# A change to a kernel

A Trainium2 kernel in raw Bass. Each change is traced through the code before it is run; then its result is given, and at the end why.

## The inputs

From the reference program:

~~~python
D_MODEL = 1024
BATCH = 1
SEQ = 512
DEPTH = 1
DEC_BATCH = 8
DEC_SEQ = 1
PAST_LEN = 2048
PAGE_SIZE = 128
MIX_WIDTH = D_MODEL
HEAD_DIM = 64
ATTN_WIDTH = MIX_WIDTH // 2
N_Q_HEADS = ATTN_WIDTH // HEAD_DIM
N_KV_HEADS = 2
GQA_GROUP = N_Q_HEADS // N_KV_HEADS
KV_WIDTH = N_KV_HEADS * HEAD_DIM
WINDOW = 128
GM_WIDTH = MIX_WIDTH - ATTN_WIDTH
GM_GROUPS = 4
GM_DIM = GM_WIDTH // GM_GROUPS
CHUNK = 128
D_FF = 2816
PLE_DIM = 256
IN_COLS = ATTN_WIDTH + 2 * KV_WIDTH + 2 * GM_WIDTH
SPLITS = (ATTN_WIDTH, ATTN_WIDTH + KV_WIDTH, ATTN_WIDTH + 2 * KV_WIDTH,
          ATTN_WIDTH + 2 * KV_WIDTH + GM_WIDTH)
RMS_EPS = 1e-6
LN_EPS = 1e-5
ATTN_SCALE = HEAD_DIM ** -0.5
kernel_name = "hymba_swa_sink_gmlp_macaron_step"
_drawn_inputs = setup_inputs
def setup_inputs(seed: int = 0) -> dict:
    key = jax.random.key(seed)
    ks = iter(jax.random.split(key, 40))
    f32 = jnp.float32
    L, D, F = DEPTH, D_MODEL, D_FF
    def nrm(shape, scale):
        return jax.random.normal(next(ks), shape, f32) * scale
    def gain(shape):
        return 1.0 + nrm(shape, 0.05)
    return {
        "x_prompt": nrm((BATCH, SEQ, D), 1.0),
        "x_sample": nrm((DEC_BATCH, DEC_SEQ, D), 1.0),
        "cache_k_win": nrm((L, DEC_BATCH, WINDOW, N_KV_HEADS, HEAD_DIM), 1.0),
        "cache_v_win": nrm((L, DEC_BATCH, WINDOW, N_KV_HEADS, HEAD_DIM), 1.0),
        "p_prompt": nrm((L, BATCH, SEQ, PLE_DIM), 1.0),
        "p_sample": nrm((L, DEC_BATCH, DEC_SEQ, PLE_DIM), 1.0),
        "g_ffn1": gain((L, D)),
        "w1_ffn1": nrm((L, D, F), D ** -0.5),
        "w3_ffn1": nrm((L, D, F), D ** -0.5),
        "w2_ffn1": nrm((L, F, D), F ** -0.5),
        "g_mix": gain((L, D)),
        "w_in": nrm((L, D, IN_COLS), D ** -0.5),
        "b_in": nrm((L, IN_COLS), 0.02),
        "attn_sinks": nrm((L, N_Q_HEADS), 0.5),
        "gm_ln_g": gain((L, GM_WIDTH)),
        "gm_ln_b": nrm((L, GM_WIDTH), 0.02),
        "gm_w_s": nrm((L, GM_GROUPS, CHUNK, CHUNK), CHUNK ** -0.5),
        "gm_b_s": 1.0 + nrm((L, GM_GROUPS, CHUNK), 0.1),
        "w_out": nrm((L, MIX_WIDTH, D), MIX_WIDTH ** -0.5),
        "b_out": nrm((L, D), 0.02),
        "g_ffn2": gain((L, D)),
        "w1_ffn2": nrm((L, D, F), D ** -0.5),
        "w3_ffn2": nrm((L, D, F), D ** -0.5),
        "w2_ffn2": nrm((L, F, D), F ** -0.5),
        "g_ple": gain((L, D)),
        "w_ple_gate": nrm((L, D, D), D ** -0.5),
        "w_ple_proj": nrm((L, PLE_DIM, D), PLE_DIM ** -0.5),
        "g_final": gain((D,)),
    }
def setup_inputs(seed=0):
    import zlib
    import numpy as np
    out = dict(_drawn_inputs(seed))
    spreads = {}
    factors = {'attn_sinks': 8.0, 'gm_ln_b': 2.855, 'b_out': 3.337, 'g_ffn2': 3.458, 'g_ple': 169.957}
    for name, (base, spread) in spreads.items():
        noise = np.random.default_rng([zlib.crc32(name.encode()), seed]).standard_normal(out[name].shape)
        drawn = base * np.exp(spread * noise) if base else spread * noise
        out[name] = __import__('jax').numpy.asarray(drawn.astype(out[name].dtype))
    for name, factor in factors.items():
        out[name] = (out[name] * factor).astype(out[name].dtype)
    return out
~~~

## The kernel

This version passes the check below. Parts that the changes do not touch are left out, as marked.

~~~python
import collections
from contextlib import ExitStack
import concourse.bass as bass
from concourse import mybir
F32 = mybir.dt.float32
F32R = mybir.dt.float32r
I32 = mybir.dt.int32
ALU = mybir.AluOpType
ACT = mybir.ActivationFunctionType
AX_X = mybir.AxisListType.X
P = 128
D, FF, PLE = 1024, 2816, 256
TP, TS = 512, 8
T = TP + TS
HALF = T // 2
NB = TP // P
KD, KF, KP = D // P, FF // P, PLE // P
HD, NQ, NKV, GQ = 64, 8, 2, 4
# ... lines 19 to 24 left out
GELU_K = 0.044715 ** 0.5
RSQRT_SEED = 1597463007.0
IN_ORDER = ("k", "v", "q0", "g0", "q1", "g1", "q2", "g2", "q3", "g3", "u0", "u1", "u2", "u3")
# ... lines 28 to 34 left out
C_BOUT, C_Q, C_K, C_V, C_U, C_G, C_FIN, C_LNG, C_LNB, N_COLS = 32, 40, 44, 45, 46, 50, 54, 62, 66, 70
Q = HALF
N_IN = 14
SLOT_CELL = (1, 3, 5, 8, 10, 12)
# ... lines 39 to 52 stand in the diff
CHUNKS = ((0, 1, 2), (3, 4, 5), (6, 7), (8, 9, 10))
GROUPS = ((0, 1), (2, 3, 4), (5, 6, 7))
LAST_GROUPS = ((0, 1, 2), (3, 4, 5), (6, 7))
N_STD = 8
N_UNIT = 18
UNIT_STEPS = ("w_sum13", "w_hi_a", "w_sum24", "w_hi_13", "w_lo_a", "w_hi_24", "w_lo_13", "w_hi_22", "w_lo_24",
              "w_lo_22")
def ffn_loads():
    loads = [("up", (0, 1, 2)), ("up", (3, 4, 5)), ("up", (6, 7))]
    chunk = 0
    for p in range(2, KF // 2):
        loads += [("unit", 2 * p - 4), ("unit", 2 * p - 3)]
        if p in (3, 6, 8, 10):
            loads += [("down", chunk, ms) for ms in (LAST_GROUPS if chunk == 3 else GROUPS)]
            chunk += 1
    return loads
def ffn_steps():
    loads = ffn_loads()
    steps = []
# ... lines 72 to 91 left out
    last = None
    for i, (kind, *arg) in enumerate(loads):
        ahead = prep(i + 1)
        if kind == "up":
            for n in arg[0]:
                steps.append(("up", n))
                steps += side[n]
            last = "std"
        elif kind == "unit":
            j, = arg
            p = 2 + j // 2
            first = j % 2 == 0
            if loads[i + 1][0] == "unit":
                q = [ahead[0:1], ahead[1:3], ahead[3:5], ahead[5:7], ahead[7:10]]
            else:
                q = [[], ahead[0:1], ahead[1:2], ahead[2:3], []]
            steps.append(("prod", j, 1))
# ... lines 109 to 127 stand in the diff
            elif j == 2:
                steps += [("h_hi", 1), ("h_lo", 1)]
# ... lines 130 to 138 stand in the diff
            first = ms[0] == 0
            j = loads[i - 1][1] if first else None
            p = None if j is None else 2 + j // 2
            n = len(ms)
# ... lines 143 to 154 stand in the diff
            else:
                for r, m in enumerate(ms):
                    steps += [("down", c, m)] + q[r] + [("x_add", c, m)]
                    if c == 3 and m in (4, 5):
                        steps.append(("p_turn", m - 4))
                    elif c == 3 and m == 6:
                        steps.append(("p_split",))
            last = "down"
# ... lines 163 to 167 left out
def weight_plan(steps):
    done, count = {}, 0
# ... lines 170 to 187 left out
    cell, slot, free, raw, index = {}, {}, {}, {}, {}
# ... lines 189 to 195 left out
        index[key] = len(index)
# ... lines 197 to 275 left out
    steps = []
# ... lines 277 to 286 left out
def hybrid_decoder_layer(nc, a, o):
    steps = mixer_steps()
    ffn = ffn_steps()
    done, cell, slot, free, raw, index = weight_plan(ffn)
    with ExitStack() as ctx:
        def sb(name, shape, dt=F32, scope=ctx):
            return scope.enter_context(nc.sbuf_tensor(name, shape, dt))
        def skip(scope, nbytes, name):
            sb(name, [P, nbytes // 4], scope=scope)
        def sem(name):
            return ctx.enter_context(nc.semaphore(name))
        x = sb("x", [P, KD, T])
        tt = sb("tt", [P, 3, T])
        ta, tb, tq = tt[:, 0, :], tt[:, 1, :], tt[:, 2, :]
# ... lines 301 to 312 left out
        W_CELL, XO = 512 * 4, 7 * 4 * Q * 4
        with ExitStack() as s:
            wh = sb("w_hi", [P, 14, 512], F32R, s)
            with ExitStack() as under:
                w_raw = sb("w_raw", [P, 14, 512], scope=under)
            wl = sb("w_lo", [P, 14, 512], F32R, s)
            w_a2 = sb("w_a2", [P, 2, 1024], scope=s)
            xo_hi = sb("xo_hi", [P, 7, 4, Q], F32R, s)
            with ExitStack() as under:
                xo_raw = sb("xo_raw", [P, 7, 4, Q], scope=under)
            xo_lo = sb("xo_lo", [P, 7, 4, Q], F32R, s)
            h_hi = sb("h_hi", [P, KD, T], F32R, s)
# ... lines 325 to 331 stand in the diff
            x_rows = sb("x_rows", [P, NB, D], scope=s)
            sq_rows = sb("sq_rows", [P, 2, D], scope=s)
            xs_rows = sb("xs_rows", [P, D], scope=s)
            rows = sb("rows", [N_COLS, P], scope=s)
# ... lines 336 to 396 left out
        ps = ctx.enter_context(nc.psum_tensor("ps", [P, 8, 512], F32))
        raw_in = [sem(f"raw_in{i}") for i in range(10)]
        w_hi_ready, w_lo_ready = sem("w_hi_ready"), sem("w_lo_ready")
        unit_done = sem("unit_done")
# ... lines 401 to 413 left out
        stat_summed, root_ready = sem("stat_summed"), sem("root_ready")
        stat_spread, rstd_ready = sem("stat_spread"), sem("rstd_ready")
        dve_step = sem("dve_step")
        a_ready, silu_ready = sem("a_ready"), sem("silu_ready")
# ... lines 418 to 424 stand in the diff
        xn_made, xo_summed = sem("xn_made"), sem("xo_summed")
        xo_hi_ready, xo_lo_ready = sem("xo_hi_ready"), sem("xo_lo_ready")
        mix_in = sem("mix_in")
        cache_in, ws_in = sem("cache_in"), sem("ws_in")
# ... lines 429 to 476 left out
        def w_cells(t, s, j, name, n=1):
            c = cell[("unit", s, j)] + CELL[name]
            return t[:, c:c + n, :].rearrange("p a c -> p (a c)")
        def xo_at(t, op):
            return t[:, op, :, :].rearrange("p k t -> p (k t)")
        def flat(ap):
            return ap.rearrange("p a t -> p (a t)")
# ... lines 484 to 498 left out
        def lo_wait(eng, key):
# ... lines 500 to 503 left out
            elif key in first_out:
                eng.wait_ge(out_lo, first_out.index(key) + 1)
            elif key in first_up:
                eng.wait_ge(up_lo, first_up.index(key) + 1)
            elif key in late_gates:
                eng.wait_ge(gate_lo, late_gates.index(key) + 1)
# ... lines 510 to 526 left out
        def _(sp_):
# ... lines 528 to 530 left out
            def load(key, src):
                slot_free(key)
                kn = src.shape[1]
                dst = w_at(w_raw, key).rearrange("p (k c) -> p k c", k=kn)
                sp_.dma_start(dst, src).then_inc(raw_in[slot[key]], 16)
            def load_unit(s, j):
# ... lines 537 to 544 left out
                for i, name in enumerate(("a11", "a12")):
                    slot_free((name, s, j))
                    lane = 6 + slot[("unit", s, j)] if i else 3 * slot[("unit", s, j)]
                    dst = w_cells(w_raw, s, j, name).rearrange("p (k c) -> p k c", k=4)
# ... lines 549 to 583 left out
            for u, name in enumerate(IN_ORDER):
                key = ("in", u)
                c0 = offset[name[0]] + (int(name[1]) * P if name[0] in "ug" else 0)
                if name[0] == "q":
                    j = int(name[1])
                    slot_free(key)
                    for c in range(NKV):
                        src = w_dram["w_in"][:, :, c * 256 + j * HD:c * 256 + (j + 1) * HD]
                        dst = w_at(w_raw, key).rearrange("p (k c d) -> p k c d", k=KD, c=NKV)[:, :, c, :]
                        sp_.dma_start(dst, src).then_inc(raw_in[slot[key]], 16)
# ... lines 594 to 596 left out
            for m in range(KD):
                key = ("out", m)
                slot_free(key)
                dst = w_at(w_raw, key).rearrange("p (k c) -> p k c", k=KD)
# ... lines 601 to 606 left out
            sp_.wait_ge(unit_done, done[("out", 0)])
            sp_.wait_ge(out_done, 16 * 8)
            load_ffn(1)
            sp_.wait_ge(unit_done, done[("prod", 1, N_UNIT - 1, 4)])
# ... lines 611 to 627 left out
        def _(act):
            def split_hi(key):
                act.wait_ge(raw_in[slot[key]], raw[key])
                nc.scalar.activation(w_at(wh, key), w_at(w_raw, key), ACT.Copy).then_inc(w_hi_ready, 1)
                if key in summed:
                    act.wait_ge(w_hi_ready, index[key] + 1)
                    nc.scalar.activation(w_at(wl, key), w_at(wh, key).bitcast(F32), ACT.Copy,
                                         scale=-1.0).then_inc(w_negated, 1)
            def x_hi(stat, m):
                act.wait_ge(sq_added, 9 * stat + m - 8)
                act.wait_ge(x_ready, 8 * stat + m - 7)
                nc.scalar.activation(xg[stat][0][:, m, :], x[:, m, :], ACT.Copy,
                                     scale=col(8 * stat + m)).then_inc(xg_hi_ready, 1)
                nc.scalar.activation(sq[:], x[:, m, :], ACT.Square).then_inc(sq_made, 1)
            def spread(stat):
                act.wait_ge(stat_spread, stat + 1)
                nc.scalar.activation(rstd[:, 0:TP], ps[:, 6, :], ACT.Copy).then_inc(rstd_ready, 1)
                nc.scalar.activation(rstd[:, TP:T], ps[:, 7, 8:8 + TS], ACT.Copy).then_inc(rstd_ready, 1)
            def ffn_stage(s):
                for kind, *arg in ffn:
                    if kind == "w":
                        split_hi(std_key(s, arg))
                    elif kind == "swi_a":
# ... lines 651 to 653 left out
                        else:
                            act.wait_ge(h_ready, 13 * s + f)
                        act.wait_ge(a_ready, 4 * s + f + 1)
                        nc.scalar.activation(tb, ta, ACT.Silu).then_inc(silu_ready, 1)
                    elif kind == "up" and arg[0] == 1:
                        spread(2 * s)
                    elif kind == "xo_hi":
                        i, = arg
                        op = XO_ORDER[i]
# ... lines 663 to 669 stand in the diff
                        j, = arg
                        half = slot[("unit", s, j)]
                        act.wait_ge(raw_in[3 * half], raw[("a11", s, j)])
                        act.wait_ge(raw_in[6 + half], raw[("a12", s, j)])
                        nc.scalar.activation(w_cells(wh, s, j, "a11", 2), w_cells(w_raw, s, j, "a11", 2),
                                             ACT.Copy).then_inc(unit_hi, 1)
                    elif kind == "w_hi_13":
                        j, = arg
                        act.wait_ge(w_summed, 4 * (N_UNIT * s + j) + 2)
                        nc.scalar.activation(w_cells(wh, s, j, "s1", 2), w_cells(w_raw, s, j, "s1", 2),
                                             ACT.Copy).then_inc(unit_hi, 1)
                    elif kind == "w_hi_24":
                        j, = arg
                        act.wait_ge(w_summed, 4 * (N_UNIT * s + j) + 4)
                        nc.scalar.activation(w_cells(wh, s, j, "s2", 2), w_cells(w_raw, s, j, "s2", 2),
                                             ACT.Copy).then_inc(unit_hi, 1)
                    elif kind == "w_hi_22":
                        j, = arg
                        g = N_UNIT * s + j
                        act.wait_ge(raw_in[8 + g % 2], raw[("a2", s, j)])
                        if free[("a22", s, j)]:
# ... lines 691 to 720 stand in the diff
                        if p < 2:
                            act.wait_ge(unit_done, done[("up", s, N_STD - 1)])
                            act.wait_ge(h_ready, 13 * s + 2 * p + 2)
                        else:
                            act.wait_ge(h_ready, 13 * s + 4 + p - 1)
                            if p >= 4:
                                c = (0, 0, 0, 1, 1, 1, 2)[p - 4]
                                act.wait_ge(unit_done, done[("down", s, c, KD - 1)])
                        nc.scalar.activation(flat(h_hi[:, k:k + 2, :]), flat(abuf[:, p % 2, :, :]),
                                             ACT.Copy).then_inc(h_hi_ready, 1)
                    elif kind == "x_add" and arg[0] == 3:
                        x_hi(2 * s + 1, arg[1])
                    elif kind == "p_split" and s:
                        act.wait_ge(p_ready, KP)
                        nc.scalar.activation(p_hi[:], p_t[:], ACT.Copy).then_inc(pple_hi, 1)
# ... lines 736 to 748 left out
            def x_copy(m):
                act.wait_ge(xg_lo_ready, m + 1)
                nc.scalar.activation(x[:, m, 0:TP], ps[:, X_BANK[m], :], ACT.Copy).then_inc(x_by_act, 1)
            def first_hi(m):
# ... lines 753 to 755 left out
                else:
                    act.wait_ge(x_by_dve, X_BY_DVE.index(m) + 2)
                    src = x[:, m, 0:TP]
                nc.scalar.activation(h_hi[:, m, 0:TP], src, ACT.Copy, scale=col(m)).then_inc(xg_hi_ready, 1)
# ... lines 760 to 776 left out
            act.wait_ge(unit_done, done[("down", 0, 3, KD - 1)])
# ... lines 778 to 785 left out
            ):
                act.dma_start(dst, src).then_inc(mix_in, 16)
# ... lines 788 to 796 left out
            for kind, *arg in steps:
# ... lines 798 to 805 left out
                elif kind == "cache_turn":
                    act.wait_ge(cache_turned, 1)
                    nc.scalar.activation(cache_k_t[:], ps[:, 4:6, :].rearrange("p a (b w) -> p (a b) w", w=W),
                                         ACT.Copy).then_inc(cache_taken, 1)
# ... lines 810 to 813 left out
                elif kind == "evac":
# ... lines 815 to 818 left out
                    if name[0] in "ug":
# ... lines 820 to 822 left out
                        nc.scalar.activation(tb, ta, ACT.Square, bias=cols_g[:, c:c + 1],
                                             scale=GELU_K).then_inc(gelu_sq, 1)
                        nc.scalar.activation(tq, ta, ACT.Identity, bias=col(c)).then_inc(z_done, 1)
                    else:
                        dst = {"q": q_t[:, j, :], "k": k_t[:], "v": v_t[:]}[name[0]]
# ... lines 828 to 831 left out
                elif kind == "g_turn":
                    g, bank = arg[0], 4
# ... lines 834 to 1029 left out
        def _(dve):
# ... lines 1031 to 1035 left out
            def rsqrt(stat=None):
                link(nc.vector.tensor_scalar(rs_i[:], var[:].bitcast(I32), 1, None, ALU.logical_shift_right))
                link(nc.vector.tensor_scalar(rs[:].bitcast(I32), rs_i[:], -1.0, RSQRT_SEED, ALU.mult, ALU.add))
                for i in range(3):
# ... lines 1040 to 1042 left out
                    step = nc.vector.scalar_tensor_tensor(out=rs[:], in0=rs_t[:], scalar=1.5, in1=rs[:], op0=ALU.add,
# ... lines 1044 to 1061 left out
            def x_lo(stat, m):
                dve.wait_ge(xg_hi_ready, 8 * stat + m + 1)
                nc.vector.scalar_tensor_tensor(out=xg[stat][1][:, m, :], in0=x[:, m, :], scalar=col(8 * stat + m),
                                               in1=xg[stat][0][:, m, :].bitcast(F32),
                                               op0=ALU.mult, op1=ALU.subtract).then_inc(xg_lo_ready, 1)
# ... lines 1067 to 1069 left out
            def ffn_stage(s):
                if s:
                    dve.wait_ge(out_done, 16 * 8)
                for kind, *arg in ffn:
                    if kind == "w" and arg[0] == "down":
                        key = std_key(s, arg)
                        dve.wait_ge(w_hi_ready, index[key] + 1)
                        nc.vector.tensor_tensor(w_at(wl, key), w_at(w_raw, key), w_at(wh, key).bitcast(F32),
                                                ALU.subtract).then_inc(down_lo, 1)
                    elif kind == "swi_a":
# ... lines 1080 to 1083 left out
                        else:
                            dve.wait_ge(silu_ready, 13 * s + f)
                        dve.wait_ge(unit_done, done[("up", s, 2 * f)])
                        nc.vector.tensor_tensor(halves(ta), pair(STD_PAIR[2 * f]), halves(rstd[:]),
                                                ALU.mult).then_inc(a_ready, 1)
                    elif kind == "swi_b":
                        f, = arg
                        n = 4 * s + f
                        if f:
                            dve.wait_ge(h_ready, 13 * s + f)
                        dve.wait_ge(unit_done, done[("up", s, 2 * f + 1)])
                        nc.vector.tensor_tensor(halves(tq), pair(STD_PAIR[2 * f + 1]), halves(rstd[:]),
                                                ALU.mult).then_inc(ab_ready, 1)
                        dve.wait_ge(silu_ready, 13 * s + f + 1)
                        dve.wait_ge(ab_ready, n + 1)
                        nc.vector.tensor_tensor(flat(abuf[:, f // 2, f % 2 * 2:f % 2 * 2 + 2, :]), tb, tq,
                                                ALU.mult).then_inc(h_ready, 1)
                    elif kind == "xn":
                        m, = arg
                        g_col = col(16 * s + m)
                        if m < 4:
                            nc.vector.scalar_tensor_tensor(
                                out=xo_raw[:, B11, m, :], in0=x[:, m, 0:HALF], scalar=g_col,
                                in1=rstd[:, 0:HALF], op0=ALU.mult, op1=ALU.mult)
                            nc.vector.scalar_tensor_tensor(
                                out=bbuf[:, m, :], in0=x[:, m, HALF:T], scalar=g_col,
                                in1=rstd[:, HALF:T], op0=ALU.mult, op1=ALU.mult).then_inc(xn_made, 1)
                        else:
                            nc.vector.scalar_tensor_tensor(
                                out=xo_raw[:, B21:B22 + 1, m - 4, :], in0=halves(x[:, m, :]),
                                scalar=g_col, in1=halves(rstd[:]), op0=ALU.mult, op1=ALU.mult).then_inc(xn_made, 1)
                    elif kind == "xsum":
# ... lines 1116 to 1132 stand in the diff
                        op = XO_ORDER[i]
                        dve.wait_ge(xo_hi_ready, 7 * s + i + 1)
                        nc.vector.tensor_tensor(xo_at(xo_lo, op), xo_at(xo_raw, op), xo_at(xo_hi, op).bitcast(F32),
                                                ALU.subtract).then_inc(xo_lo_ready, 1)
                    elif kind == "w_sum13":
                        j, = arg
                        g = N_UNIT * s + j
                        dve.wait_ge(raw_in[8 + g % 2], raw[("a2", s, j)])
                        cells_free = max(free[(name, s, j)] for name in ("s1", "s3", "s2", "s4"))
                        if cells_free:
                            dve.wait_ge(unit_done, cells_free)
# ... lines 1144 to 1163 stand in the diff
                        dve.wait_ge(unit_hi, 4 * g + 4)
                        nc.vector.tensor_tensor(w_cells(wl, s, j, "a22"), w_a2[:, g % 2, 512:1024],
                                                w_cells(wh, s, j, "a22").bitcast(F32),
                                                ALU.subtract).then_inc(unit_lo22, 1)
                    elif kind in ("w_lo_a", "w_lo_13", "w_lo_24"):
                        j, = arg
                        i = ("w_lo_a", "w_lo_13", "w_lo_24").index(kind)
                        name = ("a11", "s1", "s2")[i]
                        dve.wait_ge(unit_hi, 4 * (N_UNIT * s + j) + i + 1)
                        if i == 0:
                            dve.wait_ge(w_summed, 4 * (N_UNIT * s + j) + 4)
                        nc.vector.tensor_tensor(w_cells(wl, s, j, name, 2), w_cells(w_raw, s, j, name, 2),
# ... lines 1176 to 1209 stand in the diff
                        k = 2 * p % KD
                        dve.wait_ge(h_hi_ready, 11 * s + p + 1)
                        nc.vector.tensor_tensor(flat(h_lo[:, k:k + 2, :]), flat(abuf[:, p % 2, :, :]),
                                                flat(h_hi[:, k:k + 2, :]).bitcast(F32),
                                                ALU.subtract).then_inc(h_lo_ready, 1)
                    elif kind == "x_add":
                        c, m = arg
                        dve.wait_ge(unit_done, done[("down", s, c, m)])
                        if c:
                            dve.wait_ge(x_added, 24 * s + 8 * c)
                        nc.vector.scalar_tensor_tensor(out=halves(x[:, m, :]), in0=banks(*down_banks(c, m)), scalar=0.5,
                                                       in1=halves(x[:, m, :]), op0=ALU.mult,
                                                       op1=ALU.add).then_inc(x_ready if c == 3 else x_added, 1)
# ... lines 1223 to 1228 left out
                    elif kind == "p_split" and s:
                        dve.wait_ge(pple_hi, 1)
                        nc.vector.tensor_tensor(p_lo[:], p_t[:], p_hi[:].bitcast(F32), ALU.subtract).then_inc(pple_lo, 1)
# ... lines 1232 to 1234 left out
            def first_x_lo(m):
# ... lines 1236 to 1240 left out
                nc.vector.scalar_tensor_tensor(out=h_lo[:, m, 0:TP], in0=src, scalar=col(m),
                                               in1=h_hi[:, m, 0:TP].bitcast(F32), op0=ALU.mult,
                                               op1=ALU.subtract).then_inc(xg_lo_ready, 1)
# ... lines 1244 to 1249 left out
            def first_lo(n):
                key = first_up[n]
                dve.wait_ge(w_hi_ready, index[key] + 1)
                nc.vector.tensor_tensor(w_at(wl, key), w_at(w_raw, key), w_at(wh, key).bitcast(F32),
                                        ALU.subtract).then_inc(up_lo, 1)
# ... lines 1255 to 1292 left out
            for kind, *arg in steps:
                if (kind, *arg) in low_steps:
                    key = first_out[low_steps.index((kind, *arg))]
                    dve.wait_ge(w_hi_ready, index[key] + 1)
                    nc.vector.tensor_tensor(w_at(wl, key), w_at(w_raw, key), w_at(wh, key).bitcast(F32),
                                            ALU.subtract).then_inc(out_lo, 1)
# ... lines 1299 to 1325 left out
                elif kind == "soft":
                    i = arg[0]
                    j, bp, c0 = i // 2, i % 2, 16 * (i % 2)
                    dst = probs[:, bp]
# ... lines 1330 to 1524 left out
            def last_root(part, i):
# ... lines 1526 to 1529 left out
                step = nc.vector.scalar_tensor_tensor(out=rs[:, c], in0=rs_t[:, c], scalar=1.5, in1=rs[:, c], op0=ALU.add,
# ... lines 1531 to 1539 left out
            for i, (m, h) in enumerate(LAST_HALVES):
# ... lines 1541 to 1546 left out
                else:
                    dve.wait_ge(unit_done, done[("gate", m)])
                nc.vector.tensor_tensor(ta[:, t], ps[:, 2 * (m % 3) + h, 0:n], rstd[:, t], ALU.mult).then_inc(z_ready, 1)
# ... lines 1550 to 1572 left out
        def _(pe):
# ... lines 1574 to 1582 left out
            def unit(key, src, p, ready=None, between=()):
# ... lines 1584 to 1591 left out
                ins.then_inc(unit_done, 1)
# ... lines 1593 to 1602 left out
            def turn(dst, src, n=P):
                return pe.transpose(dst, src, ident[0:n, 0:n])
# ... lines 1605 to 1608 left out
            def product(s, j, r):
                g = N_UNIT * s + j
                name, op, bank, first = PRODUCT[r]
                b = 3 * UNIT_SIDE[j] + bank
                if name == "a22":
                    pe.wait_ge(unit_lo22, g + 1)
                else:
# ... lines 1616 to 1642 stand in the diff
                        ins = pe.matmul(ps[:, b, 0:Q], w[:, c, k * P:(k + 1) * P], m_[:, op, k, :],
                                        start=(first and k == 0 and n == 0), stop=(k == 3 and n == 2), skip_group_check=True)
                ins.then_inc(unit_done, 1)
            def down(s, c, m, part=None):
                key = ("down", s, c, m)
                g0 = N_UNIT * s
                if part != 1:
                    lo_wait(pe, key)
                    if c == 3:
# ... lines 1652 to 1665 stand in the diff
                            if c == 0:
                                pe.wait_ge(ab_ready, 4 * s + 4)
# ... lines 1668 to 1675 stand in the diff
                kn = 2 * len(pairs)
                ks = {None: range(kn), 0: range(4), 1: range(4, kn)}[part]
                bank, step = down_banks(c, m)
                for k in ks:
                    if m == 0 and k % 2 == 0:
                        pe.wait_ge(h_lo_ready, 11 * s + pairs[k // 2] + 1)
                    ins = k_step(key, k, (h_hi, h_lo), (2 * pairs[0] + k) % KD, bank, step, k == 0, k == kn - 1)
                if part != 0:
                    ins.then_inc(unit_done, 1)
# ... lines 1685 to 1760 left out
            for kind, *arg in steps:
# ... lines 1762 to 1813 left out
                elif kind == "g_turn":
                    g = arg[0]
                    bank = 4
# ... lines 1817 to 2026 left out
    arrays, ins, outs = {}, {}, {}
# ... lines 2028 to 2030 left out
        ins[name] = nc.dram_tensor(f"in_{name}_dram", arr.shape, _mybir.dt.from_np(arr.dtype),
                                   kind="ExternalInput").ap()
# ... lines 2033 to 2037 left out
~~~

## The check

Each version is built for the chip and then run in the instruction-level simulator with its race detector on. The run must end, and the outputs must be finite and agree with the reference within bounds. A version can fail by a data race, a semaphore race, a deadlock, NaN or inf, wrong values, a read of memory that it has not written, or a refusal by the build. The simulator fills memory that was never written with NaN and refuses most reads of bytes that still belong to an earlier tile.

## Change 1, to the kernel above

~~~diff
--- before.py
+++ after.py
@@ -39,14 +39,14 @@
 MIX_SLOTS = (3, 2, 0, 1)
 LAST_SLOTS = (5, 0, 1, 2, 3, 4)
 CELL = {"a22": 0, "a11": 1, "a12": 2, "s1": 3, "s3": 4, "s2": 5, "s4": 6}
-B11, B21, B22, U1, T3, U2, T4 = range(7)
+B11, B21, B22, T1, T3, T2, T4 = range(7)
 X_BANK = (2, 3, 4, 5, 6, 4, 5, 7)
 X_DIRECT = (0, 1, 4, 5, 6, 7)
 X_BY_DVE = (2, 3)
 X_BY_ACT = (0, 1, 7, 4, 5, 6)
-XO_ORDER = (B11, U1, U2, B21, B22, T3, T4)
-PRODUCT = {1: ("a11", B11, 0, True), 5: ("s1", U1, 2, True), 4: ("a22", T4, 0, False), 6: ("s2", U2, 0, False),
-           2: ("a12", B21, 1, True), 3: ("s4", B22, 2, False), 7: ("s3", T3, 0, False)}
+XO_ORDER = (B11, T1, T2, B21, B22, T3, T4)
+PRODUCT = {1: ("a11", B11, 2, True), 5: ("s1", T1, 0, True), 4: ("a22", T4, 2, False), 6: ("s2", T2, 2, False),
+           2: ("a12", B21, 1, False), 3: ("s4", B22, 0, False), 7: ("s3", T3, 2, False)}
 UNIT_SIDE = (1, 0, 1, 0, 0, 1, 0, 1, 0, 1, 1, 0, 1, 0, 0, 1, 0, 1)
 STD_PAIR = (0, 1, 2, 0, 1, 2, 0, 3)
 LAST_DOWN_BANKS = ((6, 1), (0, 1), (2, 2), (6, 1), (0, 1), (2, 1), (0, 1), (2, 1))
@@ -109,19 +109,19 @@
             if last == "std":
                 steps += [("h_hi", 0), ("xo_lo", 6)]
             elif last == "unit":
-                steps.append(("comb", j - 1, 22))
+                steps.append(("comb", j - 1))
             steps += q[0]
-            steps += [("prod", j, 5), ("snap", j, 1)] + q[1]
+            steps += [("prod", j, 5), ("seed", j)] + q[1]
             if last == "unit":
                 steps.append(("prod", j - 1, 4))
             steps += [("snap", j, 5)] + q[2]
-            if j == 1:
+            if j == 0:
                 steps.append(("swi_b", 3))
             if not first and last == "unit" and p > 2 and loads[i - 2][0] == "unit":
                 steps += [("h_hi", p - 1), ("h_lo", p - 1)]
             steps.append(("prod", j, 6))
-            if last == "unit":
-                steps.append(("c21", j - 1))
+            if last == "unit" and not first:
+                steps += [("silu", j - 1, 11), ("silu", j - 1, 12), ("silu", j - 1, 21)]
             steps += q[3]
             if j == 0:
                 steps.append(("h_lo", 0))
@@ -130,9 +130,7 @@
             if first and last == "unit":
                 steps.append(("h", p - 1))
             steps += [("prod", j, 2), ("snap", j, 6)] + q[4]
-            if not first:
-                steps.append(("silu", p))
-            steps += [("prod", j, 3), ("prod", j, 7), ("comb", j, 1)]
+            steps += [("prod", j, 3), ("prod", j, 7)]
             last = "unit"
         else:
             c, ms = arg
@@ -143,12 +141,12 @@
             cut = [len(ahead) * (r + 1) // n for r in range(n)]
             q = [ahead[a:b] for a, b in zip([0] + cut, cut)]
             if first and c < 3:
-                steps += [("down", c, 0), ("comb", j, 22)] + ahead[:1] + [("prod", j, 4), ("c21", j)]
+                steps += [("down", c, 0), ("comb", j)] + ahead[:1] + [("prod", j, 4)]
                 steps += [("x_add", c, 0), ("down", c, 1)] + ahead[1:2] + [("h", p)] + ahead[2:]
                 steps += [("h_hi", p), ("h_lo", p)]
                 steps += [("x_add", c, 1)]
             elif first:
-                steps += [("down_a", 0), ("comb", j, 22)] + ahead[:1] + [("prod", j, 4), ("c21", j), ("down_a", 1)]
+                steps += [("down_a", 0), ("comb", j)] + ahead[:1] + [("prod", j, 4), ("down_a", 1)]
                 steps += [("h", p), ("h_hi", p), ("down_a", 2), ("h_lo", p)] + ahead[1:]
                 for m in ms:
                     steps += [("down_b", m), ("x_add", c, m)]
@@ -325,7 +323,7 @@
             h_lo = sb("h_lo", [P, KD, T], F32R, s)
             abuf = sb("ab", [P, 2, 4, Q], scope=s)
             bbuf = sb("bb", [P, 4, Q], scope=s)
-            snap = sb("snap", [P, 3, Q], scope=s)
+            snap = sb("snap", [P, 2, Q], scope=s)
         W_END = 28 * W_CELL + 2 * 4096
         with ExitStack() as s:
             skip(s, W_END, "skip_rows")
@@ -418,7 +416,7 @@
         ab_ready = sem("ab_ready")
         h_ready, h_hi_ready, h_lo_ready = sem("h_ready"), sem("h_hi_ready"), sem("h_lo_ready")
         w_summed, unit_hi, unit_lo, unit_lo22 = sem("w_summed"), sem("unit_hi"), sem("unit_lo"), sem("unit_lo22")
-        snapped, combined, c21_done = sem("snapped"), sem("combined"), sem("c21_done")
+        seeded, snapped, combined = sem("seeded"), sem("snapped"), sem("combined")
         x_added = sem("x_added")
         w_negated, down_lo, out_lo = sem("w_negated"), sem("down_lo"), sem("out_lo")
         lo_in = [sem(f"lo_in{i}") for i in range(2)]
@@ -663,7 +661,7 @@
                         if op in (B11, B21, B22):
                             act.wait_ge(xn_made, 8 * s + 8)
                         else:
-                            act.wait_ge(xo_summed, 4 * s + 1 + (U1, T3, U2, T4).index(op))
+                            act.wait_ge(xo_summed, 4 * s + 1 + (T1, T3, T2, T4).index(op))
                         nc.scalar.activation(xo_at(xo_hi, op), xo_at(xo_raw, op),
                                              ACT.Copy).then_inc(xo_hi_ready, 1)
                     elif kind == "w_hi_a":
@@ -691,30 +689,46 @@
                             act.wait_ge(unit_done, free[("a22", s, j)])
                         nc.scalar.activation(w_cells(wh, s, j, "a22"), w_a2[:, g % 2, 512:1024],
                                              ACT.Copy).then_inc(unit_hi, 1)
+                    elif kind == "seed":
+                        j, = arg
+                        g = N_UNIT * s + j
+                        b = 3 * UNIT_SIDE[j]
+                        act.wait_ge(unit_done, done[("prod", s, j, 1)])
+                        before = j - 1 if UNIT_SIDE[max(j - 1, 0)] == UNIT_SIDE[j] else j - 2
+                        if before >= 0:
+                            p = 2 + before // 2
+                            if before % 2:
+                                act.wait_ge(h_ready, 13 * s + 4 + p - 1)
+                            else:
+                                act.wait_ge(silu_ready, 13 * s + 4 + p - 1)
+                        nc.scalar.activation(ps[:, b + 1, 0:Q], ps[:, b + 2, 0:Q], ACT.Copy).then_inc(seeded, 1)
                     elif kind == "snap":
                         j, r = arg
                         g = N_UNIT * s + j
-                        bank = 3 * UNIT_SIDE[j] + (2 if r == 5 else 0)
+                        b = 3 * UNIT_SIDE[j]
                         act.wait_ge(unit_done, done[("prod", s, j, r)])
                         if g:
-                            act.wait_ge(combined, 3 * g - {1: 2, 5: 0, 6: 1}[r])
-                        nc.scalar.activation(snap[:, (1, 5, 6).index(r), :], ps[:, bank, 0:Q],
-                                             ACT.Copy).then_inc(snapped, 1)
-                    elif kind == "c21":
-                        j, = arg
-                        act.wait_ge(unit_done, done[("prod", s, j, 4)])
-                        dst = bbuf[:, 2, :] if j % 2 else abuf[:, j // 2 % 2, 2, :]
-                        nc.scalar.activation(dst, ps[:, 3 * UNIT_SIDE[j], 0:Q], ACT.Copy,
-                                             scale=-1.0 if j % 2 else 1.0).then_inc(c21_done, 1)
+                            act.wait_ge(combined, g)
+                        if r == 5:
+                            nc.scalar.activation(snap[:, 1, :], ps[:, b, 0:Q], ACT.Copy).then_inc(snapped, 1)
+                        else:
+                            nc.scalar.activation(snap[:, 0, :], ps[:, b + 2, 0:Q], ACT.Copy).then_inc(snapped, 1)
                     elif kind == "silu":
-                        p, = arg
-                        j = 2 * p - 4
+                        j, q = arg
+                        g = N_UNIT * s + j
+                        p = 2 + j // 2
+                        b = 3 * UNIT_SIDE[j]
+                        t4 = tt[:, 0:2, :].rearrange("p a (h t) -> p (a h) t", h=2)
                         act.wait_ge(h_ready, 13 * s + 4 + p - 2)
-                        act.wait_ge(combined, 3 * (N_UNIT * s + j) + 3)
-                        act.wait_ge(c21_done, N_UNIT * s + j + 1)
-                        nc.scalar.activation(ta, flat(abuf[:, p % 2, 0:2, :]), ACT.Silu)
-                        nc.scalar.activation(tb, flat(abuf[:, p % 2, 2:4, :]), ACT.Silu,
-                                             scale=-1.0).then_inc(silu_ready, 1)
+                        if q == 11:
+                            act.wait_ge(unit_done, done[("prod", s, j, 2)])
+                            nc.scalar.activation(t4[:, 0, :], ps[:, b + 1, 0:Q], ACT.Silu)
+                        elif q == 12:
+                            act.wait_ge(combined, g + 1)
+                            nc.scalar.activation(t4[:, 1:4:2, :], t4[:, 1:4:2, :], ACT.Silu)
+                        else:
+                            act.wait_ge(unit_done, done[("prod", s, j, 4)])
+                            nc.scalar.activation(t4[:, 2, :], ps[:, b + 2, 0:Q], ACT.Silu).then_inc(silu_ready, 1)
                     elif kind == "h_hi":
                         p, = arg
                         k = 2 * p % KD
@@ -1116,17 +1130,15 @@
                         i, = arg
                         if i == 0:
                             dve.wait_ge(xn_made, 8 * s + 8)
-                            ins = nc.vector.tensor_tensor(xo_at(xo_raw, U1), xo_at(xo_raw, B11), flat(bbuf[:]), ALU.subtract)
+                            ins = nc.vector.tensor_tensor(xo_at(xo_raw, T1), flat(bbuf[:]), xo_at(xo_raw, B11), ALU.subtract)
                         elif i == 1:
                             ins = nc.vector.tensor_tensor(xo_at(xo_raw, T3), xo_at(xo_raw, B22), flat(bbuf[:]), ALU.subtract)
                         elif i == 2:
                             dve.wait_ge(xo_summed, 4 * s + 2)
-                            ins = nc.vector.scalar_tensor_tensor(out=xo_at(xo_raw, U2), in0=xo_at(xo_raw, T3), scalar=-1.0,
-                                                                 in1=xo_at(xo_raw, B11), op0=ALU.mult, op1=ALU.subtract)
+                            ins = nc.vector.tensor_tensor(xo_at(xo_raw, T2), xo_at(xo_raw, T3), xo_at(xo_raw, B11), ALU.add)
                         else:
                             dve.wait_ge(xo_summed, 4 * s + 3)
-                            ins = nc.vector.scalar_tensor_tensor(out=xo_at(xo_raw, T4), in0=xo_at(xo_raw, U2), scalar=-1.0,
-                                                                 in1=xo_at(xo_raw, B21), op0=ALU.mult, op1=ALU.subtract)
+                            ins = nc.vector.tensor_tensor(xo_at(xo_raw, T4), xo_at(xo_raw, B21), xo_at(xo_raw, T2), ALU.subtract)
                         ins.then_inc(xo_summed, 1)
                     elif kind == "xo_lo":
                         i, = arg
@@ -1144,20 +1156,20 @@
                         nc.vector.tensor_tensor(w_cells(w_raw, s, j, "s1"), w_a2[:, g % 2, 0:512],
                                                 w_a2[:, g % 2, 512:1024], ALU.add).then_inc(w_summed, 1)
                         dve.wait_ge(raw_in[3 * slot[("unit", s, j)]], raw[("a11", s, j)])
-                        nc.vector.tensor_tensor(w_cells(w_raw, s, j, "s3"), w_a2[:, g % 2, 0:512],
-                                                w_cells(w_raw, s, j, "a11"), ALU.add).then_inc(w_summed, 1)
+                        nc.vector.tensor_tensor(w_cells(w_raw, s, j, "s3"), w_cells(w_raw, s, j, "a11"),
+                                                w_a2[:, g % 2, 0:512], ALU.subtract).then_inc(w_summed, 1)
                     elif kind == "w_sum24":
                         j, = arg
                         g = N_UNIT * s + j
                         dve.wait_ge(w_summed, 4 * g + 1)
                         nc.vector.tensor_tensor(w_cells(w_raw, s, j, "s2"),
                                                 w_cells(w_raw, s, j, "s1"),
-                                                w_cells(w_raw, s, j, "a11"), ALU.add).then_inc(w_summed, 1)
+                                                w_cells(w_raw, s, j, "a11"), ALU.subtract).then_inc(w_summed, 1)
                         dve.wait_ge(raw_in[6 + slot[("unit", s, j)]], raw[("a12", s, j)])
                         dve.wait_ge(w_summed, 4 * g + 3)
                         nc.vector.tensor_tensor(w_cells(w_raw, s, j, "s4"),
-                                                w_cells(w_raw, s, j, "s2"),
-                                                w_cells(w_raw, s, j, "a12"), ALU.add).then_inc(w_summed, 1)
+                                                w_cells(w_raw, s, j, "a12"),
+                                                w_cells(w_raw, s, j, "s2"), ALU.subtract).then_inc(w_summed, 1)
                     elif kind == "w_lo_22":
                         j, = arg
                         g = N_UNIT * s + j
@@ -1176,34 +1188,28 @@
                                                 w_cells(wh, s, j, name, 2).bitcast(F32),
                                                 ALU.subtract).then_inc(unit_lo, 1)
                     elif kind == "comb":
-                        j, q = arg
+                        j, = arg
                         g = N_UNIT * s + j
                         p = 2 + j // 2
                         b = 3 * UNIT_SIDE[j]
-                        dst = bbuf if j % 2 else abuf[:, p % 2]
-                        if q == 1:
-                            dve.wait_ge(unit_done, done[("prod", s, j, 3)])
-                            dve.wait_ge(snapped, 3 * g + 3)
-                            if j % 2 == 0:
-                                dve.wait_ge(h_lo_ready, 11 * s + p - 1)
-                            nc.vector.tensor_tensor(dst[:, 0:2, :], ps[:, b + 1:b + 3, 0:Q], snap[:, 0:3:2, :],
-                                                    ALU.add).then_inc(combined, 2)
-                        else:
-                            dve.wait_ge(unit_done, done[("prod", s, j, 7)])
-                            dve.wait_ge(snapped, 3 * g + 2)
-                            if j % 2:
-                                ins = nc.vector.scalar_tensor_tensor(out=dst[:, 3, :], in0=ps[:, b, 0:Q], scalar=-1.0,
-                                                                     in1=snap[:, 1, :], op0=ALU.mult, op1=ALU.subtract)
-                            else:
-                                ins = nc.vector.tensor_tensor(dst[:, 3, :], ps[:, b, 0:Q], snap[:, 1, :], ALU.add)
-                            ins.then_inc(combined, 1)
+                        dve.wait_ge(unit_done, done[("prod", s, j, 7)])
+                        dve.wait_ge(snapped, 2 * g + 2)
+                        dve.wait_ge(h_ready, 13 * s + 4 + p - 2)
+                        dst = bbuf if j % 2 else tt[:, 0:2, :].rearrange("p a (h t) -> p (a h) t", h=2)
+                        nc.vector.tensor_tensor(dst[:, 1:4:2, :], ps[:, b:b + 3:2, 0:Q], snap[:],
+                                                ALU.add).then_inc(combined, 1)
                     elif kind == "h":
                         p, = arg
-                        g = N_UNIT * s + 2 * p - 3
+                        j = 2 * p - 3
+                        g = N_UNIT * s + j
+                        b = 3 * UNIT_SIDE[j]
+                        t4 = tt[:, 0:2, :].rearrange("p a (h t) -> p (a h) t", h=2)
                         dve.wait_ge(silu_ready, 13 * s + 4 + p - 1)
-                        dve.wait_ge(combined, 3 * g + 3)
-                        dve.wait_ge(c21_done, g + 1)
-                        nc.vector.tensor_tensor(flat(abuf[:, p % 2, :, :]), flat(tt[:, 0:2, :]), flat(bbuf[:]),
+                        dve.wait_ge(combined, g + 1)
+                        dve.wait_ge(h_lo_ready, 11 * s + p - 1)
+                        nc.vector.tensor_tensor(abuf[:, p % 2, 1:4:2, :], t4[:, 1:4:2, :], bbuf[:, 1:4:2, :], ALU.mult)
+                        dve.wait_ge(unit_done, done[("prod", s, j, 4)])
+                        nc.vector.tensor_tensor(abuf[:, p % 2, 0:4:2, :], t4[:, 0:4:2, :], ps[:, b + 1:b + 3, 0:Q],
                                                 ALU.mult).then_inc(h_ready, 1)
                     elif kind == "h_lo":
                         p, = arg
@@ -1616,27 +1622,29 @@
                     pe.wait_ge(unit_lo, 3 * g + {"a11": 1, "a12": 1, "s1": 2, "s3": 2, "s2": 3, "s4": 3}[name])
                 if j == 0 or r == 4:
                     pe.wait_ge(xo_lo_ready, 7 * s + XO_ORDER.index(op) + 1)
+                before = j - 1 if UNIT_SIDE[max(j - 1, 0)] == UNIT_SIDE[j] else j - 2
+                p = 2 + before // 2
                 if r == 1:
                     if j == 0:
                         pe.wait_ge(ab_ready, 4 * s + 3)
                     elif j == 1:
                         pe.wait_ge(a_ready, 4 * s + 4)
+                    elif before % 2:
+                        pe.wait_ge(h_ready, 13 * s + 4 + p - 1)
                     else:
-                        before = j - 1 if UNIT_SIDE[j - 1] == UNIT_SIDE[j] else j - 2
-                        pe.wait_ge(c21_done, N_UNIT * s + before + 1)
-                        if j in (5, 11, 15):
-                            pe.wait_ge(x_added, 24 * s + 8 * {5: 1, 11: 2, 15: 3}[j])
+                        pe.wait_ge(silu_ready, 13 * s + 4 + p - 1)
+                    if j in (5, 11, 15):
+                        pe.wait_ge(x_added, 24 * s + 8 * {5: 1, 11: 2, 15: 3}[j])
                 elif r == 5 and j >= 2:
-                    before = j - 1 if UNIT_SIDE[j - 1] == UNIT_SIDE[j] else j - 2
-                    pe.wait_ge(combined, 3 * (N_UNIT * s + before) + 2)
+                    pe.wait_ge(combined, N_UNIT * s + before + 1)
                 elif r == 6:
-                    pe.wait_ge(snapped, 3 * g + 1)
+                    pe.wait_ge(seeded, g + 1)
                 elif r == 3:
-                    pe.wait_ge(snapped, 3 * g + 2)
+                    pe.wait_ge(snapped, 2 * g + 1)
                 elif r == 7:
-                    pe.wait_ge(snapped, 3 * g + 3)
+                    pe.wait_ge(snapped, 2 * g + 2)
                 elif r == 4:
-                    pe.wait_ge(combined, 3 * g + 3)
+                    pe.wait_ge(combined, g + 1)
                 c = cell[("unit", s, j)] + CELL[name]
                 for k in range(4):
                     for n, (w, m_) in enumerate(((wh, xo_hi), (wh, xo_lo), (wl, xo_hi))):
@@ -1652,14 +1660,11 @@
                         if m == 0:
                             pe.wait_ge(x_added, 24 * s + 24)
                         elif m == 1:
-                            pe.wait_ge(c21_done, g0 + 17)
-                            pe.wait_ge(combined, 3 * (g0 + 16) + 2)
+                            pe.wait_ge(silu_ready, 13 * s + 13)
                         elif m == 2:
-                            pe.wait_ge(combined, 3 * (g0 + 17) + 1)
+                            pe.wait_ge(h_ready, 13 * s + 13)
                         else:
                             pe.wait_ge(x_ready, 16 * s + (1, 2, 3, 5, 6)[m - 3])
-                            if m == 5:
-                                pe.wait_ge(c21_done, g0 + 18)
                     else:
                         last_unit = (3, 9, 13)[c]
                         if m == 0:
@@ -1668,8 +1673,7 @@
                             else:
                                 pe.wait_ge(x_added, 24 * s + 8 * c)
                         elif m == 1:
-                            pe.wait_ge(c21_done, g0 + last_unit)
-                            pe.wait_ge(combined, 3 * (g0 + last_unit - 1) + 2)
+                            pe.wait_ge(silu_ready, 13 * s + 4 + last_unit // 2 + 1)
                         else:
                             pe.wait_ge(x_added, 24 * s + 8 * c + m - 1)
                 pairs = CHUNKS[c]
~~~

### Trace

**Step 1, the diff in order.**
- Constants: `U1`/`U2` become `T1`/`T2`. `PRODUCT` moves product 1 to bank b+2, 5 to b, 3 to b, and 4, 6, 7 to b+2. Product 2 stays in b+1 with first=False.
- Step list: one `comb` per unit; `seed` replaces `snap 1`; `swi_b 3` moves from j=1 to j=0; `c21` goes; `silu` becomes three steps.
- Down steps: new `comb`, no `c21`.
- `snap` shrinks to [P,2,Q]; `seeded` replaces `c21_done`.
- ACT: the `seed`, `snap` and `silu` bodies.
- DVE: signs in `xsum`, `w_sum13` and `w_sum24`; new `comb` and `h`.
- PE: waits of `product` and `down`.

**Step 2, algebra.** T1=B12−B11, T3=B22−B12, T2=T3+B11, T4=B21−T2. S1=A21+A22, S3=A11−A21, S2=S1−A11, S4=A12−S2.
- Bank b+2 holds P1, then P1+P6 (snap 0), then +P7, then +P4. With T4 negated, the last is C21.
- Bank b holds P5 (snap 1), then P5+P3.
- `comb` adds `ps[:, b:b+3:2]` to `snap[:]`: block 1 = P5+P3+P1+P6 = C12; block 3 = P1+P6+P7+P5 = C22.
- Bank b+1 = seed P1 + P2 = C11.

All four agree with the Winograd form, and blocks 0..3 keep the old meaning. The removed `scale=-1.0` factors match the removed negative operands.

**Step 3, does P2 really add to the ACT-written seed?** Product 2 never has start, so its bits must be set in bank 1 or 4, columns 0..259. ACT writes neither set nor clear the bits, and a matmul without the first flag adds where the bit is set (the Trainium skill, PSUM). `STD_PAIR` puts up 5 on pair 2 and up 6 on pair 0; `swi` reads these pairs as two half-width outputs, so all Q columns of banks 4 and 1 were written by matmuls. No unit product clears those banks now. `down` groups restart a bank but cover its output again, leaving the bits set. The body of `k_step` is left out; the printed reads need full Q columns. The seed is fp32, legal for ACT into PSUM.

**Step 4, seed ordering.** `seed` waits for product 1. Product 6 has `pe.wait_ge(seeded, g + 1)` and overwrites b+2 only afterwards; product 2 follows product 6 on PE. Was b+1 still being read? For j=0 (b=3) `ab_ready 4s+3` covers `swi_b 2` on banks 4,5, and bank 3 was read by the earlier `swi_a 2`, on the same Vector queue. For j=1 (b=0), `a_ready 4s+4` covers banks 0,1. Later units wait for silu or h of `before`.

**Step 5, `before` by hand.** j=2→0: silu_ready 5, issued in unit 1. j=3→1: h_ready 5, `h 2` issued in unit 2. j=4→3 (both side 0): `h 3`, issued in the down block. j=5→3, though side 1 was last used by unit 2; h_ready 6 is later than silu_ready 6, so this is stronger. The same holds for j=11 and 15. j=9→7, j=10→9, j=16→14, j=17→15: the h or silu stands in an earlier step each time. Product 5 waits for `combined` of `before`, whose comb was bank b's last reader, except for j=5, 11 and 15: there it was the down block's `x_add`, covered by the `x_added` wait at product 1.

**Step 6, snapshots.** Two increments per unit: snap 5 gives 2g+1, snap 6 gives 2g+2. Product 3 waits 2g+1, product 7 waits 2g+2. Each snap waits `combined` ≥ g, so the previous comb has read both rows. At s=1, j=0, g=18 and 18 combs have run. Product 4 waits g+1, so it cannot alter b+2 under the comb.

**Step 7, tt as comb target.** The even comb writes t4 rows 1 and 3. Could `swi_b 3` still need tb? For j=0 the comb waits h_ready 13s+4, which is exactly `swi_b 3`. That step is now in unit 0, ahead of `comb 0` in unit 1; left in unit 1 it would follow the wait. For j=2 the wait is 5, from `h 2`, t4's last reader. `silu 11` has the same guard. `silu 12` works in place after `combined`. `silu 21` waits for product 4, and only it increments `silu_ready`; ACT is strict FIFO, and its rows are read only after that last one. The total is 4+9=13 per stage.

**Step 8, h and abuf.** `h` waits silu_ready, combined g+1, and h_lo_ready 11s+p−1. For p=2 that is `h_lo 0`, issued in unit 0; for p=3, `h_lo 1` in unit 2. The removed abuf guard of comb reappears here. Product 4 of j precedes the PSUM read of b+1:b+3, and product 2 precedes product 4 on PE. The multiply has a single PSUM input. bbuf rows 1,3 are rewritten only after the preceding h.

**Step 9, bank conflicts.** `comb` reads b and b+2, and ACT reads b+1 in `silu 11`: different banks. `seed` touches b+1 and b+2 while product 5 fills b. `prod j-1 4` runs on the other side, or has finished before a down block ends. `snap 6` on b+2 overlaps products 2 and 3 on b+1 and b. No pair meets.

**Step 10, down.** c=0, m=1 waits silu_ready 4+1+1=6, unit 2's silu; c=1 gives 9 (p=6); c=2 gives 11 (p=8). In c=3, m=1 uses banks 0,1 and waits 13, the silu of unit 16. m=2 uses banks 2 and 4; bank 4 is now read by `h 10`, covered by h_ready 13s+13. m=5 uses bank 3, last read by comb 17, which h_ready 13 implies. Before `down_a 2`, the list has comb, product 4 and h, so no cycle forms.

**Step 11, leftovers.** Does `swi_a 3` precede `swi_b 3` now? Its step is in left-out lines, but PE at `prod 1 1` already needs `a_ready` 4 and the unit branch has no `swi_a`, so it lies in the up part. `snap` only shrinks. XO order still matches product order 1, 5, 6, 2, 3, 7, 4. Semaphore count is unchanged.

**Step 12, weighing.** No fault was found. The riskiest new access is product 2 accumulating onto the ACT seed in b+1; `pe.wait_ge(seeded, g + 1)` orders it and the earlier full-width up matmuls leave the bits set. The residual risk is in unprinted users of banks 1 and 4. The forecast is a pass.

Verdict before the run: it passes the check (chance of passing: 80 in 100).

### Result

The version passed the check. It also gave the right result on a Trainium2 chip.

## Why change 1 passed

A near version deadlocked:

~~~text
DeadlockException: Deadlock detected!
simulate(): machine quiescent with 33 timeline(s) still parked — deadlock:
  core 0 I-103: parked on SemWait { wait: SyncWait { sync_type: semaphore, id: 112, ant_name: Some("unit_done"), wait_mode: sem_ge_imm, wait_value: Some(19), wait_reg: None }, receive_overhead_ns: 0 }
  core 0 I-2243: parked on SemWait { wait: SyncWait { sync_type: semaphore, id: 137, ant_name: Some("sq_made"), wait_mode: sem_ge_imm, wait_value: Some(1), wait_reg: None }, receive_overhead_ns: 35 }
[cut]
~~~

From that version to this one:

~~~diff
--- before.py
+++ after.py
@@ -116,5 +116,5 @@
                 steps.append(("prod", j - 1, 4))
             steps += [("snap", j, 5)] + q[2]
-            if j == 1:
+            if j == 0:
                 steps.append(("swi_b", 3))
             if not first and last == "unit" and p > 2 and loads[i - 2][0] == "unit":
~~~

The easiest place to break is the new even-unit `comb`. It writes its results into `tt[:, 0:2, :]`, which `swi_b` 3 still reads as `tb`. It therefore waits `dve.wait_ge(h_ready, 13 * s + 4 + p - 2)`. For unit 0 that is h_ready ≥ 13s+4, and the fourth increment comes only from `("swi_b", 3)`, on the same Vector queue.

`("comb", 0)` is appended near the head of unit 1. The test `if j == 0:` puts `swi_b` 3 in unit 0, ahead of it.

With `if j == 1:` it follows `comb` 0, after `prod` 5, `seed` and `snap` 5. The Vector queue then stops at a wait whose only increment stands behind it. This comes from the code; the Trainium skill's VectorE, as a strict FIFO, cannot step over the wait. The run reports 33 parked timelines, among them waits for `unit_done` ≥ 19 and `sq_made` ≥ 1. The printed part names no wait on h_ready, so these are likely downstream victims.

The kernel before the change also had `swi_b` 3 in unit 1. Its `comb` wrote `abuf` or `bbuf` and had no h_ready wait, and the `silu` that wrote `ta` and `tb` came later in that unit.

The trace in hindsight. The forecast was right. Step 7 decided it: it found that unit 0's `comb` needs h_ready 13s+4, that `swi_b` 3 gives it, and that leaving it in unit 1 "would follow the wait". That is exactly the near version's deadlock. Recounted, one detail is false: step 4 says that product 6 "overwrites b+2", but its `PRODUCT` entry has first=False, so it adds P6 to the P1 held there, as step 2 says. The seed must still read b+2 before that, so the ordering argument stands. Step 12 named the accumulation onto the ACT-written seed as the riskiest access; the near run points to the queue order instead. Step 3 rested on the left-out body of `k_step` and other unprinted users of banks 1 and 4. The passing check and the right result on the chip settle that doubt for these inputs.

To carry over. When a change moves a result into a scratch buffer and adds a wait for its last reader, find the step that gives the awaited increment and confirm that it stands earlier whenever it is on the same in-order queue.
